# A change to a kernel

A Trainium2 kernel in Tile. Each change is traced through the code before it is run; then its result is given, and at the end why.

## The inputs

From the reference program:

~~~python
D_MODEL = 2048
BATCH = 1
SEQ = 256
DEPTH = 1
D_MIX = D_MODEL
SSD_WIDTH = D_MIX // 2
ATT_WIDTH = D_MIX - SSD_WIDTH
SSD_HEAD_DIM = 64
SSD_HEADS = SSD_WIDTH // SSD_HEAD_DIM
SSD_GROUPS = 2
SSD_STATE = 128
SSD_CHUNK = 128
CONV_WIDTH = 4
CONV_CH = SSD_WIDTH + 2 * SSD_GROUPS * SSD_STATE
ATT_HEAD_DIM = 64
ATT_HEADS = ATT_WIDTH // ATT_HEAD_DIM
ATT_KV_HEADS = 4
ATT_GROUP = ATT_HEADS // ATT_KV_HEADS
KV_WIDTH = ATT_KV_HEADS * ATT_HEAD_DIM
CMP_BLOCK = 32
CMP_STRIDE = 16
CMP_HIDDEN = 256
SEL_BLOCK = 64
N_SELECT = 16
WINDOW = 512
Q_BLOCK = 128
N_BRANCH = 3
ROPE_THETA = 500000.0
ROPE_DIM = ATT_HEAD_DIM // 4
D_FF = -((-8 * D_MODEL) // (3 * 256)) * 256
NORM_EPS = 1e-6
NEG_INF = -1e30
FORCE_SCORE = 1e4
IN_WIDTHS = (SSD_WIDTH, CONV_CH, SSD_HEADS, ATT_WIDTH, KV_WIDTH, KV_WIDTH, KV_WIDTH, KV_WIDTH, KV_WIDTH, KV_WIDTH, ATT_HEADS * N_BRANCH)
D_IN = sum(IN_WIDTHS)
D_MIX_2 = D_MODEL
D_FOX = D_MIX_2 // 2
D_HGRN = D_MIX_2 - D_FOX
FOX_HEADS = 8
def setup_inputs(seed=0):
    out = dict(first_inputs(seed))
    for name, value in second_inputs(seed + 1).items():
        if name != "x":
            out[name + "_2"] = value
    return out
def setup_inputs(seed=0):
    import zlib
    import numpy as np
    out = dict(_drawn_inputs(seed))
    spreads = {}
    factors = {'conv_b': 2.723,
     'cmp_pe_k': 8.0,
     'g_mix_pre_2': 2.698,
     'g_hgrn_out_2': 34.892,
     'g_mix_post_2': 32.732,
     'g_ffn_pre_2': 41.439,
     'conv_b_2': 40.329,
     'g_ffn_post_2': 187.303,
     'g_ple_in_2': 189.705,
     'g_ple_post_2': 200.0}
    for name, (base, spread) in spreads.items():
        noise = np.random.default_rng([zlib.crc32(name.encode()), seed]).standard_normal(out[name].shape)
        drawn = base * np.exp(spread * noise) if base else spread * noise
        out[name] = jnp.asarray(drawn.astype(out[name].dtype))
    for name, factor in factors.items():
        out[name] = (out[name] * factor).astype(out[name].dtype)
    return out
~~~

## The kernel

This version passes the check below. Parts that the changes do not touch are left out, as marked.

~~~python
from contextlib import ExitStack
import numpy as np
import concourse.bass as bass
import concourse.tile as tile
from concourse import mybir
F32 = mybir.dt.float32
F32R = mybir.dt.float32r
U32 = mybir.dt.uint32
AF = mybir.ActivationFunctionType
OP = mybir.AluOpType
AX = mybir.AxisListType
T = 256
D = 2048
KD = D // 128
FF = 5632
NF = FF // 128
EPS = 1e-6
NEG = -1e30
HEADS = 16
# ... lines 20 to 27 stand in the diff
def _columns(table, spec):
    at = 0
    for name, n in spec:
        table[name] = (at, at + n)
        at += n
    return at
N_PAR = _columns(PAR, [
# ... lines 35 to 41 stand in the diff
    ("ident", 128), ("tri", 128), ("ones", 128), ("after", 128), ("cos", 16), ("sin", 16),
    ("causal", 256), ("cmp_bias", 30), ("cmp_keep", 30), ("diag8", 8), ("hg", 768),
])
def constants():
    c = np.zeros((128, N_CST), np.float32)
    def put(name, a):
        lo, hi = CST[name]
        c[:len(a), lo:hi] = np.asarray(a, np.float32).reshape(len(a), hi - lo)
    i = np.arange(128)
# ... lines 51 to 71 left out
    put("hg", hg)
    return c
class Net:
    def __init__(self, ctx, tc, a, out):
        self.tc, self.nc, self.a, self.out = tc, tc.nc, a, out
        self.fix = ctx.enter_context(tc.tile_pool(name="fix", bufs=1))
# ... lines 78 to 86 stand in the diff
        return (eng or self.nc.vector).tensor_tensor(out, x, y, op=op)
    def stt(self, out, x, s, y, op0, op1, **kw):
        return self.nc.vector.scalar_tensor_tensor(out, x, s, y, op0=op0, op1=op1, **kw)
    def ts(self, out, x, s1, s2, op0, op1=None, eng=None):
        kw = {} if op1 is None else {"op1": op1}
        return (eng or self.nc.vector).tensor_scalar(out, x, s1, s2, op0=op0, **kw)
    def mm(self, out, l, r, start=True, stop=True):
        return self.nc.tensor.matmul(out, l, r, start=start, stop=stop, skip_group_check=True)
    def slot(self, shape, name, dt=F32, tag="keep"):
        return self.big.tile(shape, dt, name=name, tag=tag, bufs=SLOTS[tag][0])
    def small(self, shape, name):
        return self.wk.tile(shape, F32, name=name, tag="m1", bufs=6)
    def bank(self, shape, name="m", tag="a"):
        return self.mp.tile(shape, F32, name=name, tag=tag, bufs=BANKS[tag])
    def reserve(self, t):
# ... lines 102 to 108 stand in the diff
    def cst(self, name, rows=128):
        lo, hi = CST[name]
        return self.cst_t[:rows, lo:hi]
    def operand(self, n, name, tag="keep"):
        per = SLOTS[tag][1] // 2
        tiles = [self.slot([128, per, 2, T], f"{name}{i}", F32R, tag) for i in range(-(-n // per))]
        return [tiles[k // per][:, k % per] for k in range(n)]
    def hidden(self, name):
        return self.operand(28, name) + self.operand(16, name + "w", "work")
    def split(self, xs, k, x, gain=None):
        t = xs[k]
        if gain is None:
            self.act(t[:, 0], x)
            self.tt(t[:, 1], x, t[:, 0].bitcast(F32), OP.subtract)
        else:
            self.act(t[:, 0], x, scale=gain)
            self.stt(t[:, 1], x, gain, t[:, 0].bitcast(F32), OP.mult, OP.subtract)
    def weights(self, src, n):
        nc = self.nc
        raw = self.ring.tile([128, RING], F32, name="raw", tag="raw", bufs=4)
        hi = self.ring.tile([128, RING], F32R, name="hi", tag="hi")
        lo = self.ring.tile([128, RING], F32R, name="lo", tag="lo")
# ... lines 131 to 137 left out
    def lin_b(self, src, ft, ks, xs, step):
        ps = self.st.tile([128, 2, T], F32, name="psb", tag="st")
        k0, last = ks[0], ks[-1]
        for at in range(k0, last + 1, step):
            n = min(step, last + 1 - at)
            with self.urgent():
                hi, lo = self.weights(src[ft, :, at:at + n, :], n * 128)
# ... lines 145 to 150 left out
    def lead_b(self, src, n, xs, feed=None):
        ps = [self.st.tile([128, 2, T], F32, name=f"psl{f}", tag="st") for f in range(n)]
        for at in range(0, KD, 2):
            if feed:
                feed(at)
            with self.urgent():
                hi, lo = self.weights(src[:n, :, at:at + 2, :].rearrange("f p k c -> p f (k c)"), n * 256)
# ... lines 158 to 164 left out
    def joined(self, ps):
        c = self.wk.tile([128, T], F32, name="jc", tag="jc")
        self.act(c, ps[:, 1])
        m = self.wk.tile([128, T], F32, name="jm", tag="jm")
        self.tt(m, ps[:, 0], c, OP.add)
        return m
    def lin_a(self, src, c, w, xs, step, ps=None):
        if ps is None:
            ps = [self.st.tile([128, 512], F32, name=f"psa{i}", tag="st") for i in range(2)]
        for at in range(0, len(xs), step):
# ... lines 175 to 185 stand in the diff
                    self.mm(p, xh, l, start=False, stop=False)
                    self.mm(p, xl, h, start=False, stop=k == len(xs) - 1)
        return ps
    def scaled(self, out, ps, r):
        self.turn ^= 1
        if self.turn:
            self.act(out, ps, scale=r)
        else:
            self.ts(out, ps, r, None, OP.mult)
    def chunk(self, src, c, w, xs, step, r, dst):
        ps = self.lin_a(src, c, w, xs, step)
        lo, hi = c * w, (c + 1) * w
        with self.urgent():
            for b, e, t, at in dst:
                x, y = max(lo, b), min(hi, e)
                if x < y:
                    for i in range(2):
                        self.scaled(t[:, i, at + x - b:at + y - b], ps[i][:, x - lo:y - lo], r[:, i:i + 1])
    def sum_squares(self, acc, k, x, scale=1.0):
        if k == 0:
            self.act(acc, x, AF.Square, scale=scale)
        else:
            sq = self.wk.tile([128, T], F32, name="sq", tag="sq", bufs=2)
            self.act(sq, x, AF.Square, scale=scale)
# ... lines 210 to 216 stand in the diff
        if n > 16:
            self.act(r, m, AF.Ln)
            self.act(r, r, AF.Exp, scale=-0.5)
        else:
            self.tt(r, m, self.mhalf[:, :n], OP.pow, self.nc.gpsimd)
        self.tt(q, r, r, OP.mult)
        self.stt(q, q, -0.5, m, OP.mult, OP.mult)
        self.stt(r, q, 1.5, r, OP.add, OP.mult)
        return r
    def across(self, acc, name, tag):
        p = self.bank([128, T], name, tag) if tag else self.st.tile([128, T], F32, name=name, tag="st")
        self.mm(p, self.cst("ones"), acc)
# ... lines 229 to 236 stand in the diff
            self.mm(p[:, i:i + 1], rb[:1, i * 128:(i + 1) * 128], self.cst("ones", 1)[:, :1])
        r = self.fix.tile([128, 2], F32, name=name, tag="rcol", bufs=2)
        self.nc.vector.tensor_copy(r, p)
        return r
    def flip(self, out, x):
        self.nc.tensor.transpose(out, x, self.cst("ident")[:x.shape[0], :x.shape[0]])
    def moved(self, out, ps):
        self.turn ^= 1
        if self.turn:
            self.act(out, ps)
        else:
            self.nc.vector.tensor_copy(out, ps)
    def load(self):
        nc = self.nc
        self.par_t = self.fix.tile([128, N_PAR], F32, name="par")
        self.cst_t = self.fix.tile([128, N_CST], F32, name="cst")
        self.h = self.fix.tile([128, KD, T], F32, name="h")
        self.mhalf = self.fix.tile([128, 16], F32, name="mhalf")
        nc.vector.memset(self.mhalf, -0.5)
        with self.urgent():
            nc.sync.dma_start(self.par_t[:, :16], self.a["par"][:, :16])
    def first_operand(self):
        self.acc = self.fix.tile([128, T], F32, name="acc0", tag="acc", bufs=2)
        self.xs = self.operand(KD, "xs", "operand")
        def feed(k):
            nc = self.nc
# ... lines 263 to 270 stand in the diff
        return feed
    def feature_tile(self, out, src, ft, xs, rb):
        ps = self.lin_b(src, ft, range(KD), xs, 8)
        with self.urgent():
            self.tt(out, self.joined(ps), rb, OP.mult)
    def cmp_columns(self):
        self.kc = self.slot([128, 4, T], "kc")
        for ft in range(4):
            self.feature_tile(self.kc[:, ft], self.a["w_cmp"], ft, self.xs, self.rb)
# ... lines 280 to 291 stand in the diff
        nc, a = self.nc, self.a
        g = []
        for v in range(2):
            pe = self.par("pe_v" if v else "pe_k").rearrange("p (a k) -> p a k", a=2)
            g0 = self.slot([128, 2, 2, 16, 16], f"g0{v}", tag="work")
# ... lines 297 to 311 left out
        for at in range(0, 16, 4):
# ... lines 313 to 335 left out
    def cmp_tables(self):
        nc = self.nc
        hid, w2 = self.compressed()
        p = self.bank([128, 4, 16], "kcmp")
        for k in range(2):
            self.mm(p.rearrange("p g i -> p (g i)"), w2[:, 0, k].rearrange("p a d -> p (a d)"), hid[:, k, :64],
                    start=k == 0, stop=k == 1)
        self.kb = self.fix.tile([128, 4, 2, 15], F32, name="kb")
        nc.gpsimd.memset(self.kb, 0.0)
        for s in range(2):
            nc.vector.tensor_copy(self.kb[s * 64:(s + 1) * 64, :, s], p[s * 64:(s + 1) * 64, :, :N_CMP])
        self.vb = []
        hv = hid[:, :, 64:].rearrange("p k (g i) -> p k g i", g=4)
        for half in range(2):
            p = self.bank([120, 64], "vcmp")
            hh = self.small([128, 2, 2, 4, 15], "hh")
            for k in range(2):
                nc.vector.tensor_copy(hh[:, k], hv[:, k, 2 * half:2 * half + 2, None, :N_CMP].to_broadcast([128, 2, 4, 15]))
            for k in range(2):
                self.mm(p, hh[:, k].rearrange("p g j i -> p (g j i)"), w2[:, 1, k, 0], start=k == 0, stop=k == 1)
            v = self.small([120, 64], "vc")
            nc.vector.tensor_copy(v, p)
            vb = self.misc[:120, 512 * half:512 * half + 512].rearrange("p (h d) -> p h d", h=8)
            self.tt(vb, v[:, None, :].to_broadcast([120, 8, 64]),
                    self.cst("diag8", 120)[:, :, None].to_broadcast([120, 8, 64]), OP.mult)
            self.vb.append(vb)
# ... lines 362 to 368 left out
    def rope(self, dst, src, n, tag):
        c = self.cst("cos").rearrange("p (a d) -> p a d", a=2)[:, :, None, :].to_broadcast([128, 2, n, 8])
        s = self.cst("sin").rearrange("p (a d) -> p a d", a=2)[:, :, None, :].to_broadcast([128, 2, n, 8])
        t = [self.small([128, 2, 16, 8], f"rp{i}")[:, :, :n] for i in range(4)]
        x1, x2 = src[:, :, :, 0:8], src[:, :, :, 8:16]
        self.tt(t[0], x1, c, OP.mult)
        self.tt(t[1], x2, s, OP.mult)
        self.tt(t[2], x2, c, OP.mult)
        self.tt(t[3], x1, s, OP.mult)
        for d in dst:
            self.tt(d[:, :, :, 0:8], t[0], t[1], OP.subtract)
            self.tt(d[:, :, :, 8:16], t[2], t[3], OP.add)
    def flipped_pairs(self, src, name):
        out = self.slot([128, 8, T], name)
        for j in range(0, 8, 2):
            p = self.bank([128, 2, 2, 128], "fl", "b")
            for q in range(2):
                for i in range(2):
# ... lines 387 to 408 stand in the diff
        for i in range(2):
            p = self.bank([128, 16, 15], "cs")
            for j in range(8):
                self.mm(p[:, 2 * j:2 * j + 2], qu[:, j, i * 128:(i + 1) * 128], self.kb[:, j // 2])
            s = self.small([128, 16, 15], "cmps")
            mx = self.small([128, 16], "cmpm")
            bias = self.cst("cmp_bias").rearrange("p (a i) -> p a i", a=2)[:, i, None, :].to_broadcast([128, 16, 15])
            keep = self.cst("cmp_keep").rearrange("p (a i) -> p a i", a=2)[:, i, None, :].to_broadcast([128, 16, 15])
            self.tt(s, p, bias, OP.add)
            nc.vector.tensor_reduce(mx, s, axis=AX.X, op=OP.max)
            self.tt(s, s, mx[:, :, None].to_broadcast([128, 16, 15]), OP.subtract)
            self.act(s, s, AF.Exp, scale=0.125)
            nc.vector.tensor_reduce(mx, s, axis=AX.X, op=OP.add)
            nc.vector.reciprocal(mx, mx)
            self.tt(mx, mx, self.gate[:, i, :, 0], OP.mult)
            self.tt(s, s, keep, OP.mult)
            self.tt(s, s, mx[:, :, None].to_broadcast([128, 16, 15]), OP.mult)
            pt = self.bank([120, 2, 128], "cpt", "b")
            for half in range(2):
                self.flip(pt[:, half], s[:, 8 * half:8 * half + 8].rearrange("p h i -> p (h i)"))
            t = self.misc[:120, 1024 + 256 * i:1280 + 256 * i].rearrange("p (a t) -> p a t", a=2)
            self.moved(t, pt)
            self.pc.append(t)
# ... lines 432 to 435 left out
    def nsa_group(self, g, i, ma):
# ... lines 437 to 442 left out
        for q in range(2):
            scores = self.slot([128, 2, 2, T], "ns", tag="work")
            st = self.small([128, 2, 2, 2], "nst")
            for j in range(2):
# ... lines 447 to 450 left out
                for r in range(2):
                    x, lo, s = scores[:, j, r, :n], st[:, 0, j, r:r + 1], st[:, 1, j, r:r + 1]
# ... lines 453 to 479 left out
    def to_operand(self, xs, k0, src, gain=None):
        for j in range(0, 8, 2):
            p = self.bank([128, 2, 2, 128], "fl", "b")
            for q in range(2):
                for i in range(2):
                    self.flip(p[:, q, i], src[:, i, (j + q) * 128:(j + q + 1) * 128])
            for q in range(2):
                x = p[:, q].rearrange("p a b -> p (a b)")
                self.split(xs, k0 + j + q, x, None if gain is None else gain[:, j + q:j + q + 1])
    def ssd_columns(self):
        a = self.a
        cw = self.par("conv_w").rearrange("p (f j) -> p f j", j=4)
        cb = self.par("conv_b")
        self.xc = self.slot([128, 8, T], "xc")
        self.bc = self.slot([128, 4, T], "bc", tag="work")
        feed = self.first_operand()
        lead = self.lead_b(a["w_xbc"], 3, self.xs, feed)
        for ft in range(12):
# ... lines 498 to 508 stand in the diff
            with self.urgent():
                self.act(y, u, AF.Identity, scale=cw[:, ft, 3:4], bias=cb[:, ft:ft + 1])
                for s in range(1, 4):
                    self.stt(y[:, s:], u[:, :T - s], cw[:, ft, 3 - s:4 - s], y[:, s:], OP.mult, OP.add)
            if ft % 4 == 3:
# ... lines 514 to 523 stand in the diff
        def row(name):
            return self.par(name)[:, None, :].to_broadcast(n)
        x, e, q, s2 = (self.small(n, f"dt_{s}") for s in "xeqs")
        self.dt = self.fix.tile(n, F32, name="dt")
        self.tt(x, self.ug[:, :, 48:64], row("dt_bias"), OP.add)
        self.stt(e, x, -1.0, x, OP.mult, OP.min)
        self.act(e, e, AF.Exp)
        self.ts(q, e, 2.0, None, OP.add)
# ... lines 532 to 539 left out
        self.stt(self.dt, q, 2.0, x, OP.mult, OP.add)
        al = self.fix.tile([128, 16], F32, name="al")
        self.act(al, self.par("a_log"), AF.Exp)
        self.adt = self.fix.tile(n, F32, name="adt")
        self.stt(self.adt, self.dt, -1.0, al[:, None, :].to_broadcast(n), OP.mult, OP.mult)
        p = self.bank([128, 3, 16], "ac")
        for c in range(2):
            self.mm(p[:, c], self.cst("tri"), self.adt[:, c])
# ... lines 548 to 556 stand in the diff
            for f in range(0, 8, 4):
# ... lines 558 to 564 stand in the diff
        for g in range(2):
            self.flip(p[:, g], self.bc[:, g, :128])
        self.misc2 = self.slot([128, 2048], "misc2")
        bt = self.misc2[:, 512:768].rearrange("p (g s) -> p g s", g=2)
# ... lines 569 to 575 stand in the diff
            self.mm(p, bt[:, g], xd[:, 8 * g:8 * g + 8].rearrange("p h d -> p (h d)"))
            self.moved(st[:, g], p)
        self.state = st
        p = self.bank([128, 2, 2, 128], "cb")
        for g in range(2):
            for c in range(2):
                s = slice(c * 128, (c + 1) * 128)
                self.mm(p[:, g, c], self.bc[:, g, s], self.bc[:, 2 + g, s])
        self.cbm = self.misc2[:, :512].rearrange("p (g s) -> p g s", g=4)
# ... lines 585 to 630 stand in the diff
        self.tt(h, h, ps[:, 1], OP.add)
    def ffn_hidden(self, gate, up):
        self.act(gate, gate, AF.Silu)
        v = self.wk.tile([128, T], F32, name="hv", tag="hv")
        self.tt(v, gate, up, OP.mult)
        return v
    def block1(self):
        a = self.a
        self.load()
        self.ssd_columns()
        self.att_columns([0])
        self.ssd_steps()
        self.ssd_tokens()
# ... lines 644 to 665 stand in the diff
            with self.urgent():
                self.add_to_h(ft, ps)
# ... lines 668 to 673 stand in the diff
                if ft == 0:
                    rb = self.norm(acc, "n1", "c")
                g = self.joined(pg)
                self.tt(g, g, rb, OP.mult)
                self.act(g, g, AF.Silu)
            pu = self.lin_b(a["w_up"], ft, range(KD), xs, 8)
            with self.urgent():
                u = self.joined(pu)
# ... lines 682 to 685 left out
    def between(self, hs):
# ... lines 687 to 689 left out
        acc = self.fix.tile([128, T], F32, name="acc2", tag="acc", bufs=2)
        acc_w = self.fix.tile([128, T], F32, name="acc3", tag="acc", bufs=2)
        self.xs = self.operand(KD, "x2", "operand")
        for ft in range(KD):
# ... lines 694 to 722 left out
    def hgrn_head(self, h, f, q):
# ... lines 724 to 730 left out
        self.act(t, t, AF.Ln, bias=1.0)
# ... lines 732 to 769 left out
        st = w[:, :2].rearrange("p a b -> p (a b)")[:, :384].rearrange("p (c t) -> p c t", c=3)
# ... lines 771 to 814 left out
    def fox(self, ms):
# ... lines 816 to 824 left out
        self.act(t, t, AF.Ln, bias=1.0)
        self.stt(uf, uf, 0.0, t, OP.min, OP.subtract)
        scale = 128.0 ** -0.5
        self.ts(uf, uf, -(128.0 ** 0.5), None, OP.mult)
        lo, hi = CST["tri"][0], CST["ones"][1]
        tri2, tri = self.cst_t[:, lo:hi], self.cst("tri")
        mask = self.cst("causal")
        for h in range(8):
# ... lines 833 to 844 left out
            st = self.small([128, 2, 2], "fst")
            for c, (b, e, m) in enumerate(((0, 128, mask[:, 128:]), (128, 384, mask))):
                nc.vector.tensor_tensor_reduce(p[:, b:e], ps[:, b:e], m, op0=OP.add, op1=OP.min, scale=-scale,
                                               scalar=3e38, accum_out=st[:, 0, c:c + 1])
                self.act(p[:, b:e], p[:, b:e], AF.Exp, scale=-1.0, bias=st[:, 0, c:c + 1],
                         accum_out=st[:, 1, c:c + 1])
# ... lines 851 to 853 left out
            pt = self.bank([128, 3, 128], "fpt", "b")
            for c in range(3):
                self.flip(pt[:, c], p[:, 128 * c:128 * c + 128])
            t = w[:, :384]
            self.moved(t, pt.rearrange("p a b -> p (a b)"))
            o = self.bank([128, T], "fo", "c")
            v = self.fv[:, :, 128 * h:128 * h + 128]
            self.mm(o, v[:, 0], t[:, :256], stop=False)
# ... lines 862 to 868 stand in the diff
            self.tt(t, y[k], rb, OP.mult)
            self.tt(h, h, t, OP.add)
            self.split(xs, k, h, gain[:, k:k + 1])
            self.sum_squares(acc2, k, h)
    def wide(self, name, tag="keep"):
        t = [self.slot([128, 8, T], f"{name}{i}", tag=tag) for i in range(2)]
        return [x[:, k] for x in t for k in range(8)]
    def column(self, name):
        return self.fix.tile([128, T], F32, name=name, tag="acc", bufs=2)
    def project(self, pr, c, tags):
        ps = [self.bank([128, 512], f"pj{c}{i}", t) for i, t in enumerate(tags)]
        return self.lin_a(self.a["w_proj"], c, 512, pr, 2, ps)
    def mixed(self):
        a = self.a
        self.hgrn()
        ms = self.operand(8, "mf")
# ... lines 885 to 889 left out
        ms = ms + self.operand(8, "mh")
        self.to_operand(ms, 8, self.ob)
        for ft in range(KD):
# ... lines 893 to 896 left out
        acc = self.column("acc4")
        for ft in range(KD):
# ... lines 899 to 905 left out
    def ffn2(self, mix, acc):
        a = self.a
        xs, acc2 = self.operand(KD, "xg", "operand"), self.column("acc5")
        with self.urgent():
            self.add_normed(mix, acc, "n4", xs, self.par("ffn_pre"), acc2)
        cw = self.par("conv_w2").rearrange("p (f j) -> p f j", j=3)
        cb = self.par("conv_b2")
        hs = self.hidden("hg")
        rb, gate = None, None
        lead = self.lead_b(a["w_up2"], 3, xs)
        for n in range(2 * NF):
            ft = n // 2 + NF * (n % 2)
# ... lines 918 to 924 stand in the diff
                self.act(y, u, AF.Identity, scale=cw[:, ft, 2:3], bias=cb[:, ft:ft + 1])
                for s in (1, 2):
                    self.stt(y[:, s:], u[:, :T - s], cw[:, ft, 2 - s:3 - s], y[:, s:], OP.mult, OP.add)
                if n % 2 == 0:
                    self.act(y, y, AF.Silu)
# ... lines 930 to 934 left out
        acc = self.column("acc6")
        for ft in range(KD):
# ... lines 937 to 943 left out
    def block2(self):
        a, nc = self.a, self.nc
        mix, acc = self.mixed()
# ... lines 947 to 952 left out
        ff, acc = self.ffn2(mix, acc)
# ... lines 954 to 963 left out
        xs, acc2 = self.operand(KD, "xp"), self.column("acc7")
        with self.urgent():
            self.add_normed(ff, acc, "n6", xs, self.par("ple_in"), acc2)
        rows = self.slot([128, 2048], "rows")
        nc.scalar.dma_start(rows, a["row"])
        ss = self.fix.tile([128, 2, 4], F32, name="ess")
        eg = [self.slot([128, 2, 1024], f"eg{i}") for i in range(1)] + [late]
        r = None
        ht = []
        for c in range(4):
# ... lines 974 to 980 stand in the diff
                    e = eg[c // 2][:, i, 512 * (c % 2):512 * (c % 2) + 512]
                    self.tt(e, g, early[c][i] if c < 2 else e, OP.mult)
                    self.act(g, e, AF.Square, accum_out=ss[:, i, c:c + 1])
                    self.tt(e, e, rows[:, 512 * c:512 * c + 512], OP.mult, nc.gpsimd)
            if c < 2:
                t = self.slot([128, 2, 1024], f"ht{c}", tag="operand" if c else "keep")
                ht.append(t)
# ... lines 988 to 994 left out
        with self.urgent():
            nc.vector.tensor_reduce(s, ss, axis=AX.X, op=OP.add)
            r = self.rsqrt(s, 2, "n8r", 1.0 / D)
            for c in range(4):
                for i in range(2):
                    at = slice(512 * (c % 2), 512 * (c % 2) + 512)
# ... lines 1001 to 1011 left out
def tiles_b(w, cols):
    w = w[:, cols]
    k, n = w.shape
    return np.ascontiguousarray(w.reshape(k // 128, 128, n // 128, 128).transpose(2, 1, 0, 3))
def tiles_a(w, width):
    k, n = w.shape
    return np.ascontiguousarray(w.reshape(k // 128, 128, n // width, width).transpose(2, 1, 0, 3))
def by_feature(v):
    return np.asarray(v).reshape(-1, 128).T
def layout(i):
    i = {k: np.asarray(v) for k, v in i.items()}
    p = np.zeros((128, N_PAR), np.float32)
    def put(name, v):
        lo, hi = PAR[name]
        p[:, lo:hi] = v
    for name, key in (("attn", "attn_norm_w"), ("ffn", "ffn_norm_w"), ("final", "final_norm_w"),
                      ("mix_pre", "g_mix_pre_2"), ("mix_post", "g_mix_post_2"), ("ffn_pre", "g_ffn_pre_2"),
                      ("ffn_post", "g_ffn_post_2"), ("ple_in", "g_ple_in_2"),
                      ("conv_b", "conv_b"), ("ssd_norm", "ssd_norm_w"), ("conv_b2", "conv_b_2")):
        put(name, by_feature(i[key]))
    put("conv_w", i["conv_w"][0].reshape(4, 12, 128).transpose(2, 1, 0).reshape(128, 48))
    put("conv_w2", i["conv_w_2"][0].reshape(3, 88, 128).transpose(2, 1, 0).reshape(128, 264))
# ... lines 1034 to 1050 stand in the diff
    d["cmp_w2"] = np.ascontiguousarray(np.broadcast_to(w2, (2, 128, 2, 2, 64)))
    for key in ("w_out", "w_gate", "w_up", "w_down"):
        d[key] = tiles_b(i[key][0], slice(None))
    w = i["w_in_2"][0]
    d["w_fq"], d["w_fk"] = tiles_b(w, slice(0, 1024)), tiles_b(w, slice(1024, 2048))
    d["w_fv"] = tiles_a(w[:, 2048:3080], 344)
    d["w_hq"], d["w_hf"] = tiles_b(w, slice(3080, 4104)), tiles_b(w, slice(4104, 5128))
    d["w_hi"], d["w_hg"] = tiles_a(w[:, 5128:6152], 512), tiles_a(w[:, 6152:], 512)
# ... lines 1059 to 1065 left out
def kernel(**inputs):
    import concourse.bacc as bacc
    from concourse.bass_utils import run_bass_kernel_spmd
    arrays = layout(inputs)
    nc = bacc.Bacc("TRN2", target_bir_lowering=False, num_devices=1)
    a = {n: nc.dram_tensor(n, v.shape, F32, kind="ExternalInput").ap() for n, v in arrays.items()}
    out = nc.dram_tensor("out", [2, 128, D], F32, kind="ExternalOutput").ap()
    with tile.TileContext(nc, schedule_with_timeline_sim=True) as tc, ExitStack() as ctx:
        kernel_body(ctx, tc, a, out)
    r = run_bass_kernel_spmd(nc, [arrays], core_ids=[0])
    return np.asarray(r.results[0]["out"]).reshape(1, T, D)
TCKW = dict(schedule_with_timeline_sim=True)
~~~

## The check

Each version is built for the chip and then run in the instruction-level simulator with its race detector on. The run must end, and the outputs must be finite and agree with the reference within bounds. A version can fail by a data race, a semaphore race, a deadlock, NaN or inf, wrong values, a read of memory that it has not written, or a refusal by the build. The simulator fills memory that was never written with NaN and refuses most reads of bytes that still belong to an earlier tile. Tile gives a tile its slot at its first write; tiles of one tag take their slots in the order in which the code first writes them, while other ready work may be reordered; a deadlock over slots is found when the kernel is built.

## Change 1, to the kernel above

~~~diff
--- before.py
+++ after.py
@@ -20,8 +20,9 @@
 N_CMP = 15
 WA = 424
 RING = 1024
-LATE = 6
-BANKS = {"a": 2, "b": 1, "c": 1}
+Q = {"z": 4000, "ws": 4000, "wa": 4000}
+LATE = 12
+BANKS = {"a": 2, "b": 2, "c": 1}
 SLOTS = {"keep": (7, 8), "operand": (4, 8), "work": (8, 4)}
 PAR = {}
 CST = {}
@@ -35,7 +36,7 @@
     ("attn", 16), ("ffn", 16), ("final", 16), ("mix_pre", 16), ("mix_post", 16), ("ffn_pre", 16),
     ("ffn_post", 16), ("ple_in", 16),
     ("conv_w", 48), ("conv_b", 12), ("ssd_norm", 8), ("conv_w2", 264), ("conv_b2", 88),
-    ("pe_k", 32), ("pe_v", 32), ("dt_bias", 16), ("a_log", 16), ("d_skip", 16), ("b_fox", 8),
+    ("pe_k", 32), ("pe_v", 32), ("dt_bias", 16), ("a_log", 16), ("d_skip", 8), ("b_fox", 8),
     ("g_hgrn", 128),
 ])
 N_CST = _columns(CST, [
@@ -78,9 +79,9 @@
         self.big = ctx.enter_context(tc.tile_pool(name="big", bufs=1))
         self.ring = ctx.enter_context(tc.tile_pool(name="ring", bufs=3))
         self.wk = ctx.enter_context(tc.tile_pool(name="wk", bufs=2))
-        self.st = ctx.enter_context(tc.tile_pool(name="st", bufs=4, space=bass.MemoryType.PSUM))
+        self.st = ctx.enter_context(tc.tile_pool(name="st", bufs=8 - sum(BANKS.values()), space=bass.MemoryType.PSUM))
         self.mp = ctx.enter_context(tc.tile_pool(name="mp", bufs=2, space=bass.MemoryType.PSUM))
-        self.turn = 0
+        self.turn, self.ahead = 0, 4000
     def act(self, out, in_, f=AF.Copy, **kw):
         return self.nc.scalar.activation(out, in_, f, **kw)
     def tt(self, out, x, y, op, eng=None):
@@ -102,7 +103,7 @@
         t = t[:, 0, :1] if len(t.shape) == 3 else t[:, :1]
         self.nc.gpsimd.memset(t.bitcast(F32), 0.0)
     def urgent(self):
-        return self.tc.high_priority(offset=4000)
+        return self.tc.high_priority(offset=self.ahead)
     def par(self, name):
         lo, hi = PAR[name]
         return self.par_t[:, lo:hi]
@@ -175,11 +176,11 @@
             n = min(step, len(xs) - at)
             with self.urgent():
                 hi, lo = self.weights(src[c, :, at:at + n, :], n * w)
-            for j in range(n):
-                k = at + j
-                x = xs[k]
-                h, l = hi[:, j * w:(j + 1) * w], lo[:, j * w:(j + 1) * w]
-                for i in range(2):
+            for i in range(2):
+                for j in range(n):
+                    k = at + j
+                    x = xs[k]
+                    h, l = hi[:, j * w:(j + 1) * w], lo[:, j * w:(j + 1) * w]
                     p = ps[i][:, :w]
                     xh, xl = x[:, 0, i * 128:(i + 1) * 128], x[:, 1, i * 128:(i + 1) * 128]
                     self.mm(p, xh, h, start=k == 0, stop=False)
@@ -210,7 +211,8 @@
             self.tt(acc, acc, sq, OP.add, self.nc.vector if k == KD - 1 else self.nc.gpsimd)
     def rsqrt(self, p, n, name, scale, out=None):
         if n > 16:
-            r, m, q = out, self.small([128, n], name + "m"), self.small([128, n], name + "q")
+            r = out
+            m, q = (self.wk.tile([128, n], F32, name=name + x, tag="jm") for x in "mq")
         else:
             r, m, q = (self.fix.tile([128, n], F32, name=name + x, tag=f"rs{n}{x}", bufs=3) for x in "rmq")
         self.ts(m, p, scale, EPS, OP.mult, OP.add)
@@ -229,8 +231,8 @@
         return p
     def row(self, name):
         return self.fix.tile([128, T], F32, name=name, tag="rbc", bufs=2)
-    def norm(self, acc, name, tag=None):
-        return self.rsqrt(self.across(acc, name + "s", tag), T, name, 1.0 / D, self.row(name))
+    def norm(self, acc, name, tag=None, scale=1.0 / D):
+        return self.rsqrt(self.across(acc, name + "s", tag), T, name, scale, self.row(name))
     def columns(self, rb, name, tag=None):
         p = self.bank([128, 2], name, tag) if tag else self.st.tile([128, 2], F32, name=name, tag="st")
         for i in range(2):
@@ -263,8 +265,8 @@
             with self.urgent():
                 nc.sync.dma_start(self.h[:, k:k + 2], self.a["x"][:, k:k + 2])
                 if k == LATE:
-                    nc.scalar.dma_start(self.cst_t, self.a["cst"])
-                    nc.scalar.dma_start(self.par_t[:, 16:], self.a["par"][:, 16:])
+                    nc.sync.dma_start(self.cst_t, self.a["cst"])
+                    nc.sync.dma_start(self.par_t[:, 16:], self.a["par"][:, 16:])
                 for j in (k, k + 1):
                     self.split(self.xs, j, self.h[:, j], self.par("attn")[:, j:j + 1])
                     self.sum_squares(self.acc, j, self.h[:, j])
@@ -280,12 +282,14 @@
     def att_columns(self, chunks):
         if 0 in chunks:
             self.ug = self.fix.tile([128, 2, 72], F32, name="ug")
+            self.uq = self.slot([128, 2, 1024], "uq")
+            self.dst = [(0, 72, self.ug, 0), (72, 1096, self.uq, 0)]
+        elif 2 in chunks:
             self.uk = self.slot([128, 2, 512], "uk", tag="work")
-            self.dst = [(0, 72, self.ug, 0), (72, 584, self.uk, 0)]
+            self.dst.append((1096, 1608, self.uk, 0))
         else:
-            self.uq = self.slot([128, 2, 1024], "uq")
             self.uv = self.slot([128, 2, 512], "uv", tag="work")
-            self.dst += [(584, 1608, self.uq, 0), (1608, 2120, self.uv, 0)]
+            self.dst.append((1608, 2120, self.uv, 0))
         for c in chunks:
             self.chunk(self.a["w_att"], c, WA, self.xs, 2, self.r, self.dst)
     def compressed(self):
@@ -387,22 +391,20 @@
                     self.flip(p[:, q, i], src[:, i, (j + q) * 128:(j + q + 1) * 128])
             self.moved(out[:, j:j + 2].rearrange("p a b -> p (a b)"), p.rearrange("p a b c -> p (a b c)"))
         return out
-    def nsa_operands(self):
-        nc = self.nc
+    def nsa_queries(self):
         self.gates()
-        self.misc = self.slot([128, 2048], "misc")
+        qu = self.flipped_pairs(self.uq, "qu")
+        q = self.uq.rearrange("p a (n d) -> p a n d", n=16)
+        self.rope([q], q, 16, "q")
+        self.qt = self.flipped_pairs(self.uq, "qt")
+        self.cmp_scores(qu)
+    def nsa_keys(self):
         kd = self.slot([128, 2, 8, 2, 64], "kd")
         src = self.uk.rearrange("p a (n d) -> p a n d", n=8)
         for i in range(2):
             self.moved(kd[:, i], src[:, i, :, None, :].to_broadcast([128, 8, 2, 64]))
         self.rope([kd[:, :, :, 0], kd[:, :, :, 1]], src, 8, "k")
         self.kt = self.flipped_pairs(kd.rearrange("p a n c d -> p a (n c d)"), "kt")
-        qu = self.flipped_pairs(self.uq, "qu")
-        self.cmp_tables()
-        self.cmp_scores(qu)
-        q = self.uq.rearrange("p a (n d) -> p a n d", n=16)
-        self.rope([q], q, 16, "q")
-        self.qt = self.flipped_pairs(self.uq, "qt")
     def cmp_scores(self, qu):
         nc = self.nc
         self.pc = []
@@ -498,11 +500,10 @@
             u = self.wk.tile([128, T], F32, name="cu", tag="cv", bufs=3)
             if ft < 3:
                 with self.urgent():
-                    m = self.joined(lead[ft])
                     if ft == 0:
                         self.rb = self.norm(self.acc, "n0", "c")
                         self.r = self.columns(self.rb, "r0", "c")
-                    self.tt(u, m, self.rb, OP.mult)
+                    self.tt(u, self.joined(lead[ft]), self.rb, OP.mult)
             else:
                 self.feature_tile(u, a["w_xbc"], ft, self.xs, self.rb)
             y = self.xc[:, ft] if ft < 8 else self.bc[:, ft - 8]
@@ -514,10 +515,6 @@
                 y = self.xc[:, ft - 3:ft + 1] if ft < 8 else self.bc
                 y = y.rearrange("p a b -> p (a b)")
                 self.act(y, y, AF.Silu)
-    def z_columns(self):
-        self.z = self.slot([128, 2, 1024], "z")
-        for c in range(2):
-            self.chunk(self.a["w_z"], c, 512, self.xs, 2, self.r, [(0, 1024, self.z, 0)])
     def ssd_steps(self):
         nc = self.nc
         n = [128, 2, 16]
@@ -548,9 +545,8 @@
         self.mm(p[:, 2], self.cst("after"), self.adt[:, 0])
         self.acum = self.fix.tile([128, 3, 16], F32, name="acum")
         nc.vector.tensor_copy(self.acum, p)
-        self.ea = self.fix.tile([128, 2, 16], F32, name="ea")
-        self.act(self.ea, self.acum[:, 1:3], AF.Exp)
-        self.tt(self.ea[:, 1], self.ea[:, 1], self.dt[:, 0], OP.mult)
+        self.ea = self.fix.tile([128, 16], F32, name="ea")
+        self.act(self.ea, self.acum[:, 2], AF.Exp)
     def ssd_tokens(self):
         self.xt = self.slot([128, 2, 1024], "xt")
         for c in range(2):
@@ -558,7 +554,9 @@
                 p = self.bank([128, 4, 128], "fl", "b")
                 for j in range(4):
                     self.flip(p[:, j], self.xc[:, f + j, c * 128:(c + 1) * 128])
-                self.moved(self.xt[:, c, f * 128:(f + 4) * 128], p.rearrange("p a b -> p (a b)"))
+                self.tt(self.xt[:, c, f * 128:(f + 4) * 128].rearrange("p (h d) -> p h d", d=64),
+                        p.rearrange("p a (h d) -> p (a h) d", d=64),
+                        self.dt[:, c, 2 * f:2 * f + 8, None].to_broadcast([128, 8, 64]), OP.mult)
     def ssd_states(self):
         nc = self.nc
         p = self.bank([128, 2, 128], "fl", "b")
@@ -569,7 +567,7 @@
         self.moved(bt, p)
         xd = self.slot([128, 16, 64], "xdd", tag="work")
         self.tt(xd, self.xt[:, 0].rearrange("p (h d) -> p h d", h=16),
-                self.ea[:, 1, :, None].to_broadcast([128, 16, 64]), OP.mult)
+                self.ea[:, :, None].to_broadcast([128, 16, 64]), OP.mult)
         st = self.slot([128, 2, 512], "stt", tag="work")
         for g in range(2):
             p = self.bank([128, 512])
@@ -585,46 +583,60 @@
         self.tt(self.cbm, p.rearrange("p g c l -> p (g c) l"), self.cst("tri")[:, None, :].to_broadcast([128, 4, 128]), OP.mult)
     def ssd_mix(self):
         nc = self.nc
-        self.y = self.slot([128, 2, 1024], "y")
+        self.y = self.slot([128, 8, T], "y")
         for c in range(2):
-            self.tt(self.y[:, c].rearrange("p (h d) -> p h d", h=16),
-                    self.xt[:, c].rearrange("p (h d) -> p h d", h=16),
-                    self.par("d_skip")[:, :, None].to_broadcast([128, 16, 64]), OP.mult, nc.gpsimd)
-        for c in range(2):
+            at = slice(128 * c, 128 * c + 128)
             for g in range(2):
-                yp = self.bank([128, 8, 64], "yp", "c")
+                yp = self.bank([128, 4, 128], "yp", "c")
                 dec = self.slot([128, 8, 128], "dec", tag="work")
+                er = self.slot([128, 4, 128], "er", tag="work") if c else None
                 for q in range(2):
                     ap = self.bank([128, 4, 128], "ar")
                     d = dec[:, 4 * q:4 * q + 4]
                     for j in range(4):
                         h = 8 * g + 4 * q + j
                         self.mm(ap[:, j], self.adt[:, c, h:h + 1].to_broadcast([128, 128]), self.cst("tri"))
-                        self.ts(d[:, j], ap[:, j], self.acum[:, c, h:h + 1], 0.0, OP.subtract, OP.min)
-                    self.act(d, d, AF.Exp)
+                        a = self.acum[:, c, h:h + 1]
+                        if j < 2:
+                            self.ts(d[:, j], ap[:, j], a, 0.0, OP.subtract, OP.min)
+                        else:
+                            self.act(d[:, j], ap[:, j], AF.Relu, scale=-1.0, bias=a)
+                    self.act(d[:, :2], d[:, :2], AF.Exp)
+                    self.act(d[:, 2:], d[:, 2:], AF.Exp, scale=-1.0)
+                    if c:
+                        for s in range(2):
+                            rows = slice(64 * s, 64 * s + 64)
+                            self.act(er[rows, 2 * q:2 * q + 2], ap[rows].rearrange("p (a s) l -> p a s l", s=2)[:, :, s], AF.Exp)
+                    self.tt(d, d, self.cbm[:, 2 * g + c, None, :].to_broadcast([128, 4, 128]), OP.mult)
                     for j in range(4):
                         h = 8 * g + 4 * q + j
-                        self.stt(d[:, j], self.cbm[:, 2 * g + c], self.dt[:, c, h:h + 1], d[:, j], OP.mult, OP.mult)
-                        self.mm(yp[:, 4 * q + j], d[:, j], self.xt[:, c, 64 * h:64 * h + 64])
-                y = self.y[:, c, 512 * g:512 * (g + 1)]
-                self.tt(y, y, yp.rearrange("p h d -> p (h d)"), OP.add)
-                if c == 1:
-                    op = self.bank([128, 8, 64], "yo", "b")
-                    self.mm(op.rearrange("p h d -> p (h d)"), self.bc[:, 2 + g, 128:], self.state[:, g])
-                    t = dec[:, :4].rearrange("p a (b d) -> p (a b) d", d=64)
-                    self.tt(t, op, self.ea[:, 0, 8 * g:8 * g + 8, None].to_broadcast([128, 8, 64]), OP.mult)
-                    self.tt(y, y, t.rearrange("p h d -> p (h d)"), OP.add, nc.gpsimd)
-    def ssd_gate(self):
-        ss = self.fix.tile([128, 2], F32, name="yss")
-        for c in range(2):
-            self.act(self.z[:, c], self.z[:, c], AF.Silu)
-        for c in range(2):
-            y = self.y[:, c]
-            self.tt(y, y, self.z[:, c], OP.mult)
-            self.act(self.z[:, c], y, AF.Square, accum_out=ss[:, c:c + 1])
-        r = self.rsqrt(ss, 2, "yr", 1.0 / 1024)
-        for c in range(2):
-            self.scaled(self.y[:, c], self.y[:, c], r[:, c:c + 1])
+                        o = yp[64 * (j % 2):64 * (j % 2) + 64, 2 * q + j // 2]
+                        self.mm(o, self.xt[:, c, 64 * h:64 * h + 64], d[:, j])
+                for j in range(4):
+                    k = 4 * g + j
+                    self.stt(self.y[:, k, at], self.xc[:, k, at], self.par("d_skip")[:, k:k + 1], yp[:, j], OP.mult, OP.add)
+                if c:
+                    op = self.bank([128, 4, 128], "yo", "b")
+                    for j in range(4):
+                        self.mm(op[:, j], self.state[:, g, 128 * j:128 * j + 128], self.bc[:, 2 + g, 128:])
+                    self.tt(er, er, op, OP.mult)
+                    y = self.y[:, 4 * g:4 * g + 4, at]
+                    self.tt(y, y, er, OP.add, nc.gpsimd)
+    def ssd_gate(self, ms):
+        z = self.slot([128, 8, T], "z")
+        acc = self.column("acc8")
+        for ft in range(8):
+            self.feature_tile(z[:, ft], self.a["w_z"], ft, self.xs, self.rb)
+            if ft % 4 == 3:
+                v = z[:, ft - 3:ft + 1].rearrange("p a b -> p (a b)")
+                with self.urgent():
+                    self.act(v, v, AF.Silu)
+                    for k in range(ft - 3, ft + 1):
+                        y = self.y[:, k]
+                        self.tt(y, y, z[:, k], OP.mult)
+                        self.split(ms, k, y, self.par("ssd_norm")[:, k:k + 1])
+                        self.sum_squares(acc, k, y)
+        return self.norm(acc, "yn", None, 1.0 / 1024)
     def add_to_h(self, ft, ps):
         h = self.h[:, ft]
         self.tt(h, h, ps[:, 0], OP.add)
@@ -644,22 +656,26 @@
         self.ssd_states()
         self.ssd_mix()
         self.cmp_columns()
-        self.att_columns(range(1, 5))
-        self.nsa_operands()
-        self.z_columns()
-        self.ssd_gate()
+        self.misc = self.slot([128, 2048], "misc")
+        self.cmp_tables()
+        self.att_columns([1, 2])
+        self.nsa_queries()
+        self.att_columns([3, 4])
+        self.nsa_keys()
         ms = self.operand(8, "ms")
-        for t in (ms[0], ms[4]):
-            self.reserve(t)
-        self.to_operand(ms, 0, self.y, self.par("ssd_norm"))
+        rb = self.ssd_gate(ms)
         ma = [self.slot([128, 4, 2, T], f"ma{i}", F32R) for i in range(2)]
         self.nsa_attention(ma)
         ms = ms + [t[:, k] for t in ma for k in range(4)]
+        self.ahead = Q["ws"]
         for ft in range(KD):
             ps = self.lin_b(a["w_out"], ft, range(8), ms, 8)
             with self.urgent():
-                self.add_to_h(ft, ps)
+                m = self.joined(ps)
+                self.tt(m, m, rb, OP.mult)
+                self.tt(self.h[:, ft], self.h[:, ft], m, OP.add, self.nc.gpsimd)
         acc = self.fix.tile([128, T], F32, name="acc1", tag="acc", bufs=2)
+        self.ahead = Q["wa"]
         xs = self.operand(KD, "xf", "operand")
         for ft in range(KD):
             ps = self.lin_b(a["w_out"], ft, range(8, 16), ms, 8)
@@ -668,6 +684,7 @@
                 self.split(xs, ft, self.h[:, ft], self.par("ffn")[:, ft:ft + 1])
                 self.sum_squares(acc, ft, self.h[:, ft])
         hs = self.hidden("hs")
+        self.ahead = 4000
         for ft in range(NF):
             pg = self.lin_b(a["w_gate"], ft, range(KD), xs, 8)
             with self.urgent():
@@ -862,7 +879,7 @@
             self.mm(o[:, 128:], v[:, 1], t[:, 256:], start=False)
             self.split(ms, h, o)
     def add_normed(self, y, acc, name, xs, gain, acc2):
-        rb = self.norm(acc, name)
+        rb = self.norm(acc, name, "b")
         for k in range(KD):
             t = self.wk.tile([128, T], F32, name="jm", tag="jm")
             h = self.h[:, k]
@@ -918,7 +935,7 @@
             ps = lead[n] if n < len(lead) else self.lin_b(a["w_up2"], n, range(KD), xs, 8)
             with self.urgent():
                 if rb is None:
-                    rb = self.norm(acc2, "n5")
+                    rb = self.norm(acc2, "n5", "b")
                 u = self.joined(ps)
                 self.tt(u, u, rb, OP.mult)
                 y = self.wk.tile([128, T], F32, name="cv", tag="cv", bufs=3)
@@ -974,7 +991,7 @@
             ps = self.lin_a(a["w_pg"], c, 512, xs, 2)
             with self.urgent():
                 if r is None:
-                    r = self.columns(self.norm(acc2, "n7"), "r7")
+                    r = self.columns(self.norm(acc2, "n7", "b"), "r7", "b")
                 for i in range(2):
                     g = self.slot([128, 512], "sig", tag="work")
                     self.act(g, ps[i], AF.Sigmoid, scale=r[:, i:i + 1])
@@ -1034,17 +1051,18 @@
     for name, key in (("pe_k", "cmp_pe_k"), ("pe_v", "cmp_pe_v")):
         pe = i[key][0].reshape(16, 2, 64).transpose(2, 1, 0).reshape(64, 32)
         put(name, np.concatenate([pe, pe], 0))
-    for name, key in (("dt_bias", "dt_bias"), ("a_log", "a_log"), ("d_skip", "d_skip"), ("b_fox", "b_fox_f_2"),
+    for name, key in (("dt_bias", "dt_bias"), ("a_log", "a_log"), ("b_fox", "b_fox_f_2"),
                       ("g_hgrn", "g_hgrn_out_2")):
         put(name, np.broadcast_to(i[key][0][None], (128, i[key].shape[-1])))
+    put("d_skip", by_feature(np.repeat(i["d_skip"][0], 64)))
     d = {"x": np.ascontiguousarray(i["x"][0].reshape(T, KD, 128).transpose(2, 1, 0)), "par": p, "cst": constants()}
     w = i["w_in"][0]
     d["w_cmp"] = tiles_b(w, slice(3600, 4112))
     d["w_att"] = tiles_a(np.concatenate([
         w[:, 5136:5184], w[:, 2560:2576], np.zeros((D, 8), np.float32),
-        w[:, 4112:4368], w[:, 4624:4880], w[:, 2576:3600], w[:, 4368:4624], w[:, 4880:5136]], 1), WA)
+        w[:, 2576:3600], w[:, 4112:4368], w[:, 4624:4880], w[:, 4368:4624], w[:, 4880:5136]], 1), WA)
     d["w_xbc"] = tiles_b(w, slice(1024, 2560))
-    d["w_z"] = tiles_a(w[:, :1024], 512)
+    d["w_z"] = tiles_b(w, slice(0, 1024))
     d["cmp_w1"] = np.ascontiguousarray(
         np.stack([i["cmp_w1_k"][0], i["cmp_w1_v"][0]]).reshape(2, 16, 128, 256).transpose(0, 2, 1, 3))
     w2 = np.stack([i["cmp_w2_k"][0], i["cmp_w2_v"][0]]).reshape(2, 2, 128, 1, 64).transpose(0, 2, 1, 3, 4)
~~~

### Trace

1. Hunks, in order.
- Constants: `LATE` 6 to 12; `BANKS` b 1 to 2; `Q` added; `d_skip` 16 to 8 columns; `st` bufs becomes 8-5=3; `urgent` reads `self.ahead`.
- `lin_a`: `i` loop outside `j`.
- `rsqrt`: wide `m`, `q` move from tag "m1" to "jm".
- `norm`: gains `scale`.
- `feed`: cst and par loads go to the sync queue.
- `att_columns`, `nsa_queries`, `nsa_keys`: new column order and call order.
- `ssd_columns`: `joined` moves after the norm.
- `z_columns` removed; `ssd_steps` drops one `ea` plane; `ssd_tokens` scales by dt; `ssd_states` follows.
- `ssd_mix`, `ssd_gate`: y and z held features-on-partitions.
- `block1`: reordered, both `reserve` calls gone; w_out result multiplied by `rb`.
- n4 to n7 use bank tag "b"; `layout` follows.

2. PSUM count. a 2 + b 2 + c 1 + st 3 = 8 banks of 2 KiB. Every st tile is `[128, 2, T]` or `[128, 512]` fp32, exactly one bank. Is three enough when `lead_b(..., 3, ...)` holds three? In `ssd_columns` the norm and `columns` take "c": the norm's bank is released by the read in `self.ts(m, p, ...)` before `columns` writes, since `columns` needs `rb`. In `ffn2`, three leads are held and n5 now takes "b", not st. `lin_a` without `ps` takes two, and `chunk` frees them by `scaled`. The printed uses fit.

3. Can "b" be occupied when n4 to n7 ask? `early[c][i] if c < 2` is read in the last phase, and its producer is left out; four banks held there could include one b. The second b bank is what the change adds; n7's bank is freed before r7 asks. No printed line takes both.

4. Tag "jm", bufs 2: `m` and `q` fill both slots. A `joined` tile held across the norm would need a third. `ssd_columns` ft=0: norm first, then `self.tt(u, self.joined(lead[ft]), ...)`. `block1`, `w_gate` loop, ft=0: `rb = self.norm(acc, "n1", "c")` precedes `joined`. `ffn2`: norm precedes `u = self.joined(ps)`. `add_normed`: norm precedes `t`. The norms of `between` stand in left-out lines.

5. Late constants. `feed` runs at 0, 2, ..., 14, so 12 is met. Before that only `par("attn")`, columns 0 to 16, is read, and it comes from the first load. `ones` is read by n0, after the feed; Tile orders that RAW.

6. Attention columns. 72+1024+512+512 = 2120 = 5*424. Chunk 0 covers 0-424: ug 0-72, uq 0-352. Chunk 2 covers 848-1272: uq to 1096, uk 0-176. Chunk 3 covers 1272-1696: uk 176-512, uv 0-88. Chunk 4 ends at 2120. `nsa_queries` follows chunk 2 (uq complete); `nsa_keys` follows chunk 4 (uk complete). `layout` concatenates in that same order. `cmp_tables` needs `misc`, now set just before; `cmp_scores` needs `kb`, written earlier.

7. `lin_a` order: each `p` still gets k ascending, start at k=0, stop on the last k; the two banks are separate groups.

8. dt folding. `ssd_tokens`: f=0 gives heads 0-8, f=4 heads 8-16; `p` viewed as 8 x 64 matches `xt`'s 512 columns. One PSUM input, dt and output in SBUF: legal on the vector engine. The old `ea[:, 1]*dt` is now exp(acum[:,2]) times an already scaled xt, and the old factor dt in the decay is likewise inside xt. `d_skip` uses raw `xc`, not xt, so dt does not leak there.

9. `ssd_mix` first trip c=0, g=0, q=0. `ap[:, j]` holds the cumulative sum along the free axis on every partition. j=0,1: min(ap-a,0), then Exp. j=2,3: Relu(a-ap) is its negative, then Exp with scale -1. Same values. Multiplying by `cbm[:, 2g+c]`, indexed (g c), matches its making. Matmul: lhsT xt tokens x 64, rhs d tokens x 128, out 64 x 128 at partition 64*(j%2), slot 2q+j//2. Head 4q+j sits in feature tile 2q+j//2, half j%2: consistent. Start partitions 0 and 64 are legal column tiles by the Trainium skill's TensorE page.

10. Does clearing `has_written` by these starts hurt? Each output has a single start-and-stop matmul; only bits are cleared, never data. Eight outputs cover 2 halves x 4 slots, the whole of `yp` before `stt` reads it. Scalar and vector both read an `ap` bank: the skill's PSUM page says such reads collide, but Tile serializes same-bank accesses of two engines.

11. Last trip c=1, g=1, q=1. `er[rows, 2:4]` takes `ap` heads j=s and 2+s, so slot 2q+a, half s; q and s together write all of er. Exponents are sums of negative adt, finite. `op[:, j]` = state columns 128j (lhsT, state x 128) times C (state x 128 tokens): features x tokens, like er. `tt(er, er, op)` has one PSUM input; the gpsimd add uses only SBUF. Old `ea[:, 0]` equals the Exp of that exponent.

12. Gate. `w_z` as `tiles_b` is [8,128,16,128], as `lin_b` slices it. `d_skip` repeat 64, by feature, gives (128,8). `y` times silu(z), split with the gain, squares of the ungained y, scale 1/1024: the same statistic, moved behind the linear map. `rb` varies by token, the free axis of `m`, so the factor commutes. rbc has 2 slots: n0's row and yn's; n1 takes n0's after the gate's last `feature_tile`. acc0 and acc8 fit "acc".

13. Keep slots (7), in first-write order: xc, uq, xt, misc2, y, kc, misc = 7. xc, xt and misc2 end in `ssd_mix`; kc ends in the compression. qu, qt, kd, kt reuse those. By z the live set is y, misc, qt, kt, with uq, qu, kd ending independently of z. z, ms0 (ft=3), ms1 (ft=7) make 7. Do ma0, ma1 hang without `reserve`? y and z are last read in the gate's products, splits and squares, which need no ma; in attention misc, qt, kt, ms x2, ma x2 = 7. That exactly fills the tag and closes provided attention's unseen lines take no keep slot; its printed scores use "work".

14. Work slots (8): bc, stt, dec, er, with xdd ending early; the next dec waits only on earlier matmuls. uk starts later than before. Operand: xs ends with the gate, before xf. SBUF shrinks slightly in par and ea.

15. Weighing. No printed line gives a certain fault. The riskiest new access is the half-partition PSUM output of `yp` with its full-bank read, closed by the index map in step 9 and the coverage in step 10. The residual risk is slot or bank waits in left-out lines, with st at 3 and "jm" shared. The forecast is a pass.

Verdict before the run: it passes the check (chance of passing: 79 in 100).

### Result

The version passed the check.

## Why change 1 passed

A near version deadlocked:

~~~text
DeadlockException: Deadlock detected!
Tile n0q_330 (needed by I-334, InstTensorTensor from kernel.py::88) is waiting for a slot of tag 'jm' of pool 'wk' (bufs=2); all of that tag's slots are held by jm_324, n0m_329.
Tile psb_424 (needed by I-431, InstMatmult from kernel.py::95) is waiting for a slot of tag 'st' of pool 'st' (bufs=3); all of that tag's slots are held by psb_368, psl1_87, psl2_88.
Tile jc_413 (needed by I-414, InstActivation from kernel.py::86) is waiting for a slot of tag 'jc' (without tag= or offset=, a tile's tag is its name) of pool 'wk' (bufs=2); all of that tag's slots are held by jc_348, jc_358.
[cut]
~~~

From that version to this one:

~~~diff
--- before.py
+++ after.py
@@ -501,9 +501,8 @@
             if ft < 3:
                 with self.urgent():
-                    m = self.joined(lead[ft])
                     if ft == 0:
                         self.rb = self.norm(self.acc, "n0", "c")
                         self.r = self.columns(self.rb, "r0", "c")
-                    self.tt(u, m, self.rb, OP.mult)
+                    self.tt(u, self.joined(lead[ft]), self.rb, OP.mult)
             else:
                 self.feature_tile(u, a["w_xbc"], ft, self.xs, self.rb)
@@ -881,5 +880,5 @@
             self.split(ms, h, o)
     def add_normed(self, y, acc, name, xs, gain, acc2):
-        rb = self.norm(acc, name)
+        rb = self.norm(acc, name, "b")
         for k in range(KD):
             t = self.wk.tile([128, T], F32, name="jm", tag="jm")
@@ -937,5 +936,5 @@
             with self.urgent():
                 if rb is None:
-                    rb = self.norm(acc2, "n5")
+                    rb = self.norm(acc2, "n5", "b")
                 u = self.joined(ps)
                 self.tt(u, u, rb, OP.mult)
@@ -993,5 +992,5 @@
             with self.urgent():
                 if r is None:
-                    r = self.columns(self.norm(acc2, "n7"), "r7")
+                    r = self.columns(self.norm(acc2, "n7", "b"), "r7", "b")
                 for i in range(2):
                     g = self.slot([128, 512], "sig", tag="work")
@@ -1094,3 +1093,3 @@
     r = run_bass_kernel_spmd(nc, [arrays], core_ids=[0])
     return np.asarray(r.results[0]["out"]).reshape(1, T, D)
-TCKW = {}
+TCKW = dict(schedule_with_timeline_sim=True)
~~~

The weakest place is ft=0 of `ssd_columns`. The change moves the wide `m` and `q` of `rsqrt` into tag "jm", which has two slots and is also used by `joined`. Both are live together, since `self.stt(q, q, -0.5, m, OP.mult, OP.mult)` reads `m` after `q` is written. No `joined` tile whose last read needs the norm's result may therefore be open across a wide norm.

The line `self.tt(u, self.joined(lead[ft]), self.rb, OP.mult)` keeps this: the joined tile is first written after the norm's instructions.

The near version ran `m = self.joined(lead[ft])` first. Its message says `n0q_330` waits on "jm" while `jm_324` and `n0m_329` hold it. `jm_324` is freed only by `self.tt(u, m, self.rb, OP.mult)`, which needs the norm's result, which needs `n0q_330`. The waits on `psb_424` and `jc_413` are likely consequences.

The `st` pool, now three banks, hides a second cycle. In `ffn2` three leads fill it. The first is read by `joined`, whose read needs no `rb`, but its "jm" tile is first written after the norm's `m` and `q`, and these need the norm's bank. `self.norm(acc2, "n5", "b")` takes a bank elsewhere; the near version's untagged n5 would have waited forever on `st` (not run).

The deciding rule, that a slot frees only after its tile's last access, is shown by the message and the code's order.

On a chip. No chip run of this version is shown, and a pass in the simulator leaves that open.

The trace in hindsight. The forecast was right. Step 4 decided it: it counted "`m` and `q` fill both slots", said a `joined` tile held across the norm "would need a third", and found the norm first at ft=0, which is exactly what breaks the near version's cycle. Step 2 closed the `st` case in `ffn2`. Step 2 is false where it says that every st tile is `[128, 2, T]` or `[128, 512]`: the untagged norm "yn" in `ssd_gate` takes a `[128, T]` tile of tag "st" through `across`. That tile still takes one slot, so the count of eight banks stands. Step 15 ranked the `yp` output as riskiest and kept "jm" as residual doubt, although step 4 had closed it for the printed sites that it names. Steps 3, 4 and 13 leaned on left-out lines: the b banks in the last phase, the norms of `between`, and attention's keep slots. The pass settles that the build finds no slot cycle there.

To carry over. When a change moves temporaries into a tag that other code shares, or shrinks a pool, count at each call the tiles of that tag still open there, and check that those of them that wait on the call's own result, or on its temporaries by the order of a shared tag, leave slots enough for the call.
